# A change to a kernel

A Trainium2 kernel in Tile. Each change is traced through the code before it is run; then its result is given, and at the end why.

## The inputs

From the reference program:

~~~python
D_MODEL = 1024
BATCH = 1
SEQ = 2048
DEPTH = 1
D_INNER = D_MODEL
HEAD_DIM = 64
N_HEADS = D_INNER // HEAD_DIM
N_MIXERS = 2
GRID_W = 64
NA_ROWS = 8
NA_COLS = 16
NA_QBLOCK = 16
NA_KBLOCK = NA_QBLOCK + NA_COLS
DIL_PAIRS = ((128, 1), (512, 4), (2048, 16))
N_DIL_GROUPS = len(DIL_PAIRS)
RMS_EPS = 1e-6
NEG_INF = -1e30
kernel_name = "hybrid_natten_dilated_encoder"
_drawn_inputs = setup_inputs
def setup_inputs(seed: int = 0) -> dict:
    key = jax.random.key(seed)
    ks = jax.random.split(key, 10)
    f32 = jnp.float32
    n_in_a = 4 * D_INNER
    n_in_b = (3 * N_DIL_GROUPS + 1) * D_INNER
    return {
        "x": jax.random.normal(ks[0], (BATCH, SEQ, D_MODEL), f32),
        "norm_0": 1.0 + 0.02 * jax.random.normal(ks[1], (D_MODEL,), f32),
        "w_in_0": jax.random.normal(ks[2], (D_MODEL, n_in_a), f32) * D_MODEL ** -0.5,
        "rpb_0": 0.02 * jax.random.normal(ks[3], (N_HEADS, 2 * NA_ROWS - 1, 2 * NA_COLS - 1), f32),
        "w_out_0": jax.random.normal(ks[4], (D_INNER, D_MODEL), f32) * D_INNER ** -0.5,
        "norm_1": 1.0 + 0.02 * jax.random.normal(ks[5], (D_MODEL,), f32),
        "w_in_1": jax.random.normal(ks[6], (D_MODEL, n_in_b), f32) * D_MODEL ** -0.5,
        "w_out_1": jax.random.normal(ks[7], (D_INNER, D_MODEL), f32) * D_INNER ** -0.5,
        "norm_f": 1.0 + 0.02 * jax.random.normal(ks[8], (D_MODEL,), f32),
    }
def setup_inputs(seed=0):
    import zlib
    import numpy as np
    out = dict(_drawn_inputs(seed))
    spreads = {}
    factors = {'norm_0': 8.0, 'rpb_0': 24.106, 'norm_f': 8.985}
    for name, (base, spread) in spreads.items():
        noise = np.random.default_rng([zlib.crc32(name.encode()), seed]).standard_normal(out[name].shape)
        drawn = base * np.exp(spread * noise) if base else spread * noise
        out[name] = __import__('jax').numpy.asarray(drawn.astype(out[name].dtype))
    for name, factor in factors.items():
        out[name] = (out[name] * factor).astype(out[name].dtype)
    return out
~~~

## The kernel

This version passes the check below. Parts that the changes do not touch are left out, as marked.

~~~python
from contextlib import ExitStack
from types import SimpleNamespace
import numpy as np
import concourse.bass as bass
import concourse.tile as tile
from concourse import mybir
from concourse._compat import with_exitstack
from concourse.masks import make_identity
F32 = mybir.dt.float32
F32R = mybir.dt.float32r
BF16 = mybir.dt.bfloat16
I32 = mybir.dt.int32
AF = mybir.ActivationFunctionType
OP = mybir.AluOpType
PSUM = bass.MemoryType.PSUM
DRAM = bass.MemoryType.DRAM
S, D, H, HD = 2048, 1024, 16, 64
ROWS, GW, KH, KW = 32, 64, 8, 16
NK = D // 128
NU = 4 * D // 256
NP = H // 2
EPS = 1e-6
ROOT = (0.703952253, 2.38924456)
ROOT_K = 2 * (2 * ROOT[0]) ** 2
NF_SCALE = -2 * ROOT[0] * 0.375 * ROOT_K ** 2
NEG = -1e30
# ... lines 27 to 67 stand in the diff
    ctx.enter_context(tc.manual_schedule())
    dram = ctx.enter_context(tc.tile_pool(name="dram", bufs=1, space=DRAM))
    qd = [dram.tile([128, S], F32, name=f"qd{p}") for p in range(NP)]
    kd = [dram.tile([128, S], F32, name=f"kd{p}") for p in range(NP)]
    sgd = [dram.tile([128, S], F32, name=f"sgd{p}") for p in range(NP)]
    vd = [dram.tile([4, S, 128], F32, name=f"vd{u}") for u in range(2)]
    ogd = [dram.tile([128, 4, NP, 128], F32, name=f"ogd{T}") for T in range(4)]
# ... lines 75 to 81 left out
    one = ctx.enter_context(tc.tile_pool(name="one", bufs=1))
# ... lines 83 to 85 left out
    kp = pool("kp", 2)
# ... lines 87 to 89 left out
    def vh(shape, dt, nm):
# ... lines 91 to 93 left out
        return vhalf.pop(0)
    sp = pool("sp", 2)
    xp = pool("xp", 8)
    mkp = pool("mkp", 1)
    pt = pool("pt", 1)
    mp = pool("mp", 10)
    ep = pool("ep", 2)
# ... lines 101 to 105 left out
    rbp = pool("rbp", 3)
    tiny = ctx.enter_context(tc.tile_pool(name="tiny", bufs=6))
    banks = ctx.enter_context(tc.tile_pool(name="banks", bufs=8, space=PSUM))
    def bank(n, name):
        return banks.tile([128, n], F32, name=name, tag="bank")
# ... lines 111 to 113 left out
    for _ in range(8):
        nc.tensor.matmul(zp, z[:, :128], z, start=True, stop=True)
    ident = one.tile([128, 128], F32, name="ident")
# ... lines 117 to 123 left out
    g0 = one.tile([128, NK], F32, name="g0")
    accs = [one.tile([128, 512], F32, name=f"acc{i}") for i in range(2)]
# ... lines 126 to 139 left out
        kind, a, b = it
# ... lines 141 to 148 left out
    def use_item(it):
        kind, a, b = it
# ... lines 151 to 155 left out
        elif kind == "w":
            u, ph = a
# ... lines 158 to 191 left out
    def diagonal(c, home=ev, late=False):
# ... lines 193 to 227 left out
    for n, (k, j, ph, c) in enumerate(halves):
# ... lines 229 to 231 left out
    end = len(halves)
    items, seen = [], set()
    for n, (k, j, ph, c) in enumerate(halves):
# ... lines 235 to 242 left out
    runs = [0]
# ... lines 244 to 248 left out
        kind, a, b = it
# ... lines 250 to 266 left out
        for _ in range(n):
# ... lines 268 to 308 left out
    def give(kind, hp, c, t, bank_=False):
        while sum(e[1][0] in "kqg" for e in later) > 1:
# ... lines 311 to 313 left out
        to, at = (lambda o: lay(kind, o), of(kind, t)) if bank_ else (lambda o: o, t)
# ... lines 315 to 326 left out
    def group(w, a, c, n):
# ... lines 328 to 346 left out
        nc.scalar.activation(v, p, AF.Copy, scale=rth[:, t:t + 1] if t < 8 else 0.5)
# ... lines 348 to 354 left out
    def seven_products(us, c0, X1, also):
        seq = [(n, P) for n in range(len(us)) for P in order7]
        last = len(us) - 1
        A, F, B, U = {}, {}, {}, {}
        made, held = [0], []
        def load_w(n, f, home=raw):
# ... lines 361 to 374 left out
        def product(n, P):
# ... lines 376 to 380 left out
            for k in range(4):
                c = slice(k * 128, k * 128 + 128)
                for m in range(3):
                    nc.tensor.matmul(B[n, P], t[:, int(m == 2), c], x[k][int(m == 1)],
                                     start=P in (1, 6, 5) and k == 0 and m == 0, stop=k == 3 and m == 2,
                                     skip_group_check=True)
                    due(1)
        def keep(n, home=None):
            kind = us[n][0]
            U[n, 1] = home or ep([128, 512], F32, "p1")
            nc.scalar.activation(lay(kind, U[n, 1]), of(kind, B[n, 1]), AF.Copy)
# ... lines 392 to 395 left out
        def out_(n, a, c, P, u, then):
# ... lines 397 to 399 left out
            def scale():
# ... lines 401 to 461 left out
    def load_x(c0, f, k, to, cols=slice(0, 512)):
# ... lines 463 to 502 left out
    def load_s(q, *js):
        for j in js:
            if q in vsp:
# ... lines 506 to 508 left out
                for i, t in enumerate(W[q, b]):
# ... lines 510 to 513 left out
    def split_s(q, *js):
        for j in js:
# ... lines 516 to 519 left out
            split_to(h, l, VR.pop((q, j)).rearrange("p (k c) -> p k c", c=256), None)
    def part_of_values(p, X, P, i):
        o = slice(i * 128, i * 128 + 128)
        for k in range(4):
            x, w = X[uses[P][1]][k], [a[:, k % 2] for a in W[w_of[P][k // 2]]]
            for m, (a, b) in enumerate(((x[0], w[0]), (x[0], w[1]), (x[1], w[0]))):
                nc.tensor.matmul(p, a[:, o], b, start=P in (1, 6, 5) and k == 0 and m == 0, stop=k == 3 and m == 2,
                                 skip_group_check=True)
                due(1)
    def stage_one():
        us = [("k", j) for j in range(4)] + [(k, j) for j in range(4) for k in "qg"]
        X1 = {f: [(xs([128, 512], F32R, "h"), xs([128, 512], F32R, "l")) for _ in range(4)]
              for f in ("B11", "B21", "B22")}
# ... lines 533 to 539 stand in the diff
                 "T4": [(mp, 512)] * 2 + [(qp, 512)] * 2 + [(vh, 512)] * 4}
        def load(f, *ks):
            for k in ks:
                load_x(0, f, k, land[f][k])
        def split(f, t, ks, scale=None):
            for k in ks:
                if f[0] == "T":
                    X1.setdefault(f, []).append(tuple(place_of(a) for a in slots[f][2 * k:2 * k + 2]))
                split_to(*X1[f][k], land[t][k], gain(scale, k) if isinstance(scale, str) else scale)
# ... lines 549 to 553 left out
                nc.sync.dma_start(rows_in[t, j], xr[t * 128:t * 128 + 128, 512 * j:512 * j + 512])
        def square_rows(c, hs):
            for h in hs:
                t, j = 4 * c + h // 2, h % 2
                square(t, j, rows_in.pop((t, j)))
# ... lines 559 to 565 stand in the diff
                o = 512 * (b + h)
                nc.sync.dma_start(VS[f], wg[KINDS["v"] + 2 * u + a, :, o:o + 512])
        def value_sum(j, f):
            a, b, to, o = {"S1": ("A21", "A22", "A22", OP.add), "S3": ("A11", "A21", "A21", OP.subtract),
                           "S2": ("S1", "A11", "A11", OP.subtract), "S4": ("A12", "S2", "A12", OP.subtract)}[f]
            nc.vector.tensor_tensor(VS[to], VS[a], VS[b], o)
            VS[f] = s = VS[to]
            if f in vsd:
                store(("vs", f, j), 3, lambda: nc.sync.dma_start(vsd[f][j], s))
        def value_split(j, f):
            h, l = ev([128, 512], F32R, "vsh"), ev([128, 512], F32R, "vsl")
            split_to(h, l, VS[f], None)
            for i, s in enumerate((h, l)):
                store(("vs", f, j, i), 5, lambda i=i, s=s: nc.sync.dma_start(vsp[f][j, i], s.bitcast(F32)))
        def ask_rows(m):
            more_rows[m] = xp([128, 512], F32, "row"), xp([128, 512], F32, "row")
            for j in range(2):
                nc.sync.dma_start(more_rows[m][j], xr[(8 + m) * 128:(9 + m) * 128, 512 * j:512 * j + 512])
        def square_more(m):
            for j, t in enumerate(more_rows.pop(m)):
                square(8 + m, j, t)
        E, C = 6, 42
# ... lines 588 to 591 left out
        seven = seven_products(us, 0, X1, None)[2]
        made = [0]
        def forms(to):
            while made[0] <= min(to, len(seq) - 1):
                seven.form(*seq[made[0]])
                made[0] += 1
        todo = {}
        def on(i, f, *a):
            todo.setdefault(i, []).append((f, a))
        then = []
        def step(i):
            n, P = seq[i]
            seven.product(n, P)
            now, then[:] = then[:], []
# ... lines 606 to 612 stand in the diff
                f(*a)
        def first_values(k, ts=(0, 1, 2, 3)):
            x = X1["B%d1" % (k // 4 + 1)][k % 4]
            h, l = W[0, k // 2][0][:, k % 2], W[0, k // 2][1][:, k % 2]
            for m, (a, b) in enumerate(((x[0], h), (x[0], l), (x[1], h))):
                for t in ts:
                    if k == 0 and m == 0:
                        ps[t] = bank(512, "pv")
                    nc.tensor.matmul(ps[t], a[:, t * 128:t * 128 + 128], b, start=k == 0 and m == 0, stop=k % 4 == 3 and m == 2,
                                     skip_group_check=True)
                    due(1)
        def sums(*ks):
            for k in ks:
                a, b, c = land["x11"][k], land["x12"][k], land["x22"][k]
                nc.scalar.activation(b, b, AF.Copy, scale=gain("x12", k))
                nc.vector.scalar_tensor_tensor(c, c, gain("x22", k), b, op0=OP.mult, op1=OP.subtract)
                nc.vector.scalar_tensor_tensor(b, a, gain("x11", k), b, op0=OP.mult, op1=OP.subtract)
                nc.vector.scalar_tensor_tensor(a, a, gain("x11", k), c, op0=OP.mult, op1=OP.add)
        def sums4(*ks):
            for k in ks:
                d = land["x21"][k]
                nc.vector.scalar_tensor_tensor(d, d, gain("x21", k), land["x11"][k], op0=OP.mult, op1=OP.subtract)
        def first_out(n):
            kind, j = us[n]
            evac(kind, 2 * j, 0, seven.B[n, 2], then)
        parts_ = slice(0, 256), slice(256, 512)
        load_v0(0, 0, 0, cols=parts_[0], by=nc.scalar)
        load_x(0, "x11", 0, land["x11"][0], parts_[0])
        nc.scalar.activation(tiny.tile([128, 8], F32, name="t")[:, :1], ones[:, :1], AF.Sqrt)
        load_v0(0, 1, 0, cols=parts_[0])
        load_x(0, "x11", 0, land["x11"][0], parts_[1])
# ... lines 644 to 650 left out
        for n in range(2):
            seven.load(n, "A11", qp)
# ... lines 653 to 762 left out
        on(16, seven.sum, 1, "S4")
# ... lines 764 to 766 left out
        on(23, seven.scale_held)
        def ask_pair(a):
            spot = mkp([128, 3, 512], F32, "raw")
            for i, f in enumerate(("A21", "A22", "A11")):
                seven.load(a, f, lambda *_: spot[:, i])
        for a in (2, 4):
# ... lines 773 to 775 left out
            for f in ("A21", "A22", "A11"):
                on(d[1], seven.load, b, f)
            for i, n in ((2, a), (3, b)):
                on(d[i], seven.load, n, "A12")
            for i, n, f in ((4, a, "S1"), (4, a, "S2"), (5, b, "S1"), (5, b, "S2"), (6, a, "S3"), (7, b, "S3"), (8, a, "S4"), (9, b, "S4")):
                on(d[i], seven.sum, n, f)
        for n in range(E, len(us)):
            b = C + 7 * (n - E)
            d = (-9, -6 if n == E else -7, -7, -6, -5, -3)
            for f in ("A21", "A22", "A11"):
                on(b + d[0], seven.load, n, f)
            on(b + d[1], seven.load, n, "A12")
            for i, f in zip(d[2:], ("S1", "S2", "S3", "S4")):
                on(b + i, seven.sum, n, f)
# ... lines 790 to 793 left out
        for m in range(8):
            on(C + 5 * m, ask_rows, m)
            on(C + 5 * m + 4, square_more, m)
            if m % 4 == 3:
                on(C + 5 * m + 4, stats, 2 + m // 4)
        for j in range(4):
            on(C + 9 * j, value_rows, j)
            for d, f in ((3, "S1"), (4, "S3"), (5, "S2"), (6, "S4")):
                on(C + 9 * j + d, value_sum, j, f)
            for d, f in ((7, "S3"), (8, "S2")):
                on(C + 9 * j + d, value_split, j, f)
# ... lines 805 to 811 stand in the diff
                spot2 = mkp([128, 3, 512], F32, "spot")
                L2[f] = [spot2[:, k] for k in range(3)] + [lp([128, 512], F32, "land")]
            else:
                L2[f] = [(xp if f == "x21" else vh)([128, 512], F32, "land") for _ in range(4)]
# ... lines 816 to 820 left out
        def split2(f, x, *ks):
            for k in ks:
                X2.setdefault(f, []).append((xs([128, 512], F32R, "h"), xs([128, 512], F32R, "l")))
                split_to(*X2[f][k], L2[x][k], None)
        N = len(seq)
        on(N - 8, load_u1)
        on(N - 6, diagonal, 2, ev, True)
        on(N - 5, load_s, "S2", 0, 1)
        on(N - 4, spread_rstd, 2)
        on(N - 4, load_s, "S2", 2, 3)
        on(N - 3, load_s, "S3", 0, 1)
        on(N - 3, load_next, "x11")
        on(N - 1, diagonal, 3, ev, True)
        on(N - 1, load_s, "S3", 2, 3)
        for i in range(2 * E, N):
            step(i)
            forms(i + (4 if i < 17 else 5 if i < 33 else 6))
        def give_v(u, t, p, add):
            v = ev([128, 512], F32, "v")
            nc.vector.tensor_tensor(v, p, add, OP.add)
            nc.scalar.activation(v, v, AF.Copy, scale=rth[:, t:t + 1])
# ... lines 842 to 844 left out
        def late_value(P, i):
            if P in (6, 5):
                VB[P, i] = bank(512, "pv")
# ... lines 848 to 851 left out
            if P in (6, 7):
                U = U2 if P == 6 else U3
                U[i] = (ev if P == 6 else xp)([128, 512], F32, "u%d" % P)
                nc.vector.tensor_tensor(U[i], p, U1[i], OP.add)
            else:
                give_v(int(P != 3), i if P == 4 else 4 + i, p, {5: U3, 4: U1, 3: U2}[P][i])
        plan = {
# ... lines 859 to 874 left out
            (3, 0): [(split_v, 0, 0, 0), (split_v, 0, 1, 0), (load_next, "x12"), (load_v0, 0, 0, 2), (load_v0, 0, 1, 2)],
# ... lines 876 to 887 left out
    def stage_two():
        x12, x11, x21 = L2["x12"], L2["x11"], L2["x21"]
        x22 = [xp([128, 512], F32, "land") for _ in range(4)]
# ... lines 891 to 893 left out
        slots = {"T2": [(mp, 512)] * 8,
                 "T3": [(sp, 512)] * 2 + sixth[:5] + [(qp, 512)],
                 "T4": [(vh, 512)] * 4 + [(mp, 512)] * 2 + [sixth[5], (lp, 512)]}
        OW = {}
        def out_rows(k):
            def g():
                if k % 2:
                    spot = mkp([128, 3, 512], F32, "ow")
# ... lines 902 to 908 stand in the diff
            return g
        def out_sum(k, f):
            def g():
                a, b = {"T1": ("B12", "B11"), "T3": ("B22", "B12"), "T2": ("B22", "B11"), "T4": ("B21", "B22")}[f]
# ... lines 913 to 915 left out
        def out_split(k, f):
            def g():
# ... lines 918 to 920 left out
                for i, s in enumerate((h, l)):
                    store(("ow", f, k, i), 5, lambda i=i, s=s: nc.sync.dma_start(wod[f][:, k, i], s.bitcast(F32)))
            return g
        def o(k, *fs):
            return [(out_sum if f[0] == "+" else out_split)(k, "T" + f[-1]) for f in fs]
        sums_at = {}
        for k in range(4):
            n = 2 * k - 8
            for i, f in enumerate([out_rows(k), None, *o(k, "+1", "=1", "+3", "=3", "+2", "=2", "+4", "=4")]):
                if f:
                    sums_at[n + i // 7, i % 7] = f
        def also(n, i):
            if (n, i) in sums_at:
                sums_at[n, i]()
            if n == 0:
                if i == 0:
                    load_ahead()
                elif i == 1:
                    for f in load_bias(0, 0):
# ... lines 940 to 947 left out
        ahead, run, _ = seven_products(units_two, 2, X2, also)
        U1, U2, U3, B = {}, {}, {}, {}
        def half(to, ps, u):
            nc.vector.scalar_tensor_tensor(to, ps, 0.5, u, op0=OP.mult, op1=OP.add)
        def give_v(u, t, ps, add):
            v = ev([128, 512], F32, "v")
            half(v, ps, add)
# ... lines 955 to 957 left out
        def values_product(P, i):
            if P in (1, 6, 5):
                B[P, i] = bank(512, "pv")
                for Q in {1: (2,), 6: (7, 4), 5: (3,)}[P]:
                    B[Q, i] = B[P, i]
# ... lines 963 to 969 stand in the diff
            elif P == 6:
                U2[i] = ev([128, 512], F32, "u2")
                half(U2[i], ps, U1[i])
            elif P == 7:
                U3[i] = xp([128, 512], F32, "u3")
                half(U3[i], ps, U1[i])
            elif P == 5:
                give_v(1, 12 + i, ps, U3[i])
            elif P == 4:
                give_v(1, 8 + i, ps, U1[i])
# ... lines 980 to 985 left out
        def sum3(*ks):
            for k in ks:
                T3[k] = xs([128, 512], F32, "t3")
                nc.vector.tensor_tensor(T3[k], x22[k], x12[k], OP.subtract)
# ... lines 990 to 993 left out
        def sum1(*ks):
            for k in ks:
                nc.vector.tensor_tensor(x12[k], x12[k], x11[k], OP.subtract)
# ... lines 997 to 999 left out
        def form(f, x, *ks):
            for k in ks:
# ... lines 1002 to 1005 left out
                X2.setdefault(f, []).append((h, l))
                split_to(h, l, x[k], None)
        all4 = (0, 1, 2, 3)
        plan = {
            (1, 0): [(split_v, 0, 0, 2), (split_v, 0, 1, 2)],
            (1, 1): [(split_v, 0, 0, 3), (split_v, 0, 1, 3), (norm, "x12", x12, *all4)],
# ... lines 1012 to 1050 left out
    def projections():
        for n, (kind, j, ph, c) in enumerate(halves):
            state["half"] = n
            w = (KINDS[kind] + j, ph)
            for a in range(2):
# ... lines 1056 to 1064 left out
                consume(1)
                p = yield from group(w, a, c, n)
                state["event"] = clock[0]
                give(kind, 2 * j + a, c, p, True)
            state["done_halves"] = n + 1
# ... lines 1070 to 1077 stand in the diff
    def load_k(p, T):
        r0, r1 = KEY_ROWS[T]
# ... lines 1080 to 1088 stand in the diff
        def queries():
            QT[p, T] = qp([128, 512], F32, "q")
            nc.sync.dma_start(QT[p, T], qd[p][:, T * 512:T * 512 + 512])
        return queries
    def load_v(p, T):
        r0, r1 = KEY_ROWS[T]
        must(*[("v", p // 4, t) for t in range(r0 // 2, (r1 + 1) // 2)])
        rows = vd[p // 4][p % 4].rearrange("(k s) d -> k s d", s=8)[8 * r0:8 * r1]
        VT[p, T] = t = vp([128, 1024], F32, "vt").rearrange("p (s d) -> p s d", s=8)
        nc.sync.dma_start(t[:8 * (r1 - r0)], rows)
    def load_sg(p, T):
# ... lines 1100 to 1213 stand in the diff
        def keep():
            nc.sync.dma_start(ogd[T][:, :, slot(T, p)], og.rearrange("p (i q) -> p i q", i=4))
            written.add(("og", p, T))
            stored_at[p, T] = clock[0]
        store(("og", p, T), 4, keep)
    late = {}
    def late_loads():
        for j in range(2):
            nc.sync.dma_start(accs[j], bass.AP(tensor=nf.tensor, offset=nf.offset + 512 * j,
                                               ap=[[0, 128], [1, 512]]))
            store(("nf", j), 36, lambda j=j: nc.scalar.activation(accs[j], accs[j], AF.Copy, scale=float(D) ** 0.5 * NF_SCALE))
        late["nf"] = accs
    RES, G, Y = {}, {}, {}
    tiles = S // 128
    def og_ready(n):
        T = n // 4
        return all(("og", p, T) in written and clock[0] - stored_at[p, T] >= 12 for p in range(NP))
    def load_og(n):
        T, i = divmod(n, 4)
        must(*[("og", p, T) for p in range(NP)])
        G[n] = t = wp([128, NK, 128], F32, "ograw")
        nc.sync.dma_start(t, ogd[T][:, i])
    def load_res(n, j):
        RES[n, j] = rbp([128, 512], F32, "xr")
        nc.sync.dma_start(RES[n, j], x[n * 128:n * 128 + 128, 512 * j:512 * j + 512])
    def split_og(n):
        t = G[n]
        state["event"] = clock[0]
        h, l = wp([128, NK, 128], F32R, "gh"), wp([128, NK, 128], F32R, "gl")
        for j in range(2):
            s = slice(4 * j, 4 * j + 4)
            nc.scalar.activation(h[:, s], t[:, s], AF.Copy)
            nc.vector.tensor_tensor(l[:, s], t[:, s], h[:, s].bitcast(F32), OP.subtract)
        G[n] = [(h[:, i], l[:, i]) for i in range(NK)]
    squared = [0]
    def add_rows(n, j, ps):
        xr = RES.pop((n, j))
# ... lines 1251 to 1253 left out
        y, st = (raw if j and n < 1 else ev)([128, 512], F32, "y"), Y[n][1]
        Y[n][0][j] = y
        if n == tiles - 1:
            cut = [slice(0, 256), slice(256, 512)] if j else [slice(0, 512)]
# ... lines 1258 to 1280 left out
    def finish(n):
        y, st = Y[n]
# ... lines 1283 to 1303 left out
        def scale():
# ... lines 1305 to 1322 left out
    def run_roots(most=99):
        while roots and most and (roots[0][0] <= clock[0] or ended[0]):
            most -= 1
            _, n, root, scale, send = roots.pop(0)
            root()
            rooted.append((n, scale, send))
    def run_scales():
        while rooted:
            n, scale, send = rooted.pop(0)
# ... lines 1332 to 1348 left out
    def outputs():
# ... lines 1350 to 1353 left out
        def ahead(k, i=0):
# ... lines 1355 to 1362 left out
            ready["turn"] = k
# ... lines 1364 to 1366 left out
        for k, (n, j) in enumerate(turns_):
# ... lines 1368 to 1374 left out
            p = bank(512, "po")
            who = {slot(n // 4, q): q for q in range(NP)}
            for i in range(NK):
                gh, gl = G[n][i]
# ... lines 1379 to 1393 left out
            if j == 1:
                del G[n]
                finish(n)
    PAIRS = [(n, n + 1) for n in range(PLAIN, tiles - 2, 2)] + [(tiles - 1, tiles - 2)]
    LEADERS = 3
    A, F, B, U, V = {}, {}, {}, {}, {}
    TF = {}
    plain_of = {"B11": (0, 0), "B21": (1, 0), "B22": (1, 1)}
    def land(where, homes):
        for (f, k, i), h in zip(where, homes):
            TF.setdefault(f, [[None, None] for _ in range(4)])[k][i] = h
            nc.sync.dma_start(h.bitcast(F32), wod[f][:, k, i])
# ... lines 1406 to 1415 stand in the diff
        for f in ("A21", "A22"):
            load_rows_of(1, f, vh)
        for m in range(LEADERS):
            load_rest_of(m)
        land([("T2", k, i) for k in range(4) for i in range(2)], [a[k, 1] for k in range(4) for a in (woh, wol)])
        for f in ("A21", "A22"):
            load_rows_of(2, f, qp)
    def land_T4():
        land(parts7[17:], sixths() + [sp([128, 512], F32R, "t")])
    def load_rows_of(m, f, home=None):
        n, half = PAIRS[m][int(f[1]) - 1], int(f[2]) - 1
        T, i = divmod(n, 4)
        must(*[("og", p, T) for p in range(NP) if slot(T, p) // 4 == half])
        A[m, f] = (home or raw)([128, 512], F32, "raw")
        nc.sync.dma_start(A[m, f].rearrange("p (k q) -> p k q", k=4), ogd[T][:, i, 4 * half:4 * half + 4])
    def form_rows(m, P):
        src = A[m, uses[P][0]]
        F[m, P] = t = wp([128, 2, 512], F32R, "f")
        nc.scalar.activation(t[:, 0], src, AF.Copy)
        nc.vector.tensor_tensor(t[:, 1], src, t[:, 0].bitcast(F32), OP.subtract)
    def sum_rows(m, f):
        a, b, o = {"S1": ("A21", "A22", OP.add), "S2": ("S1", "A11", OP.subtract),
                   "S3": ("A11", "A21", OP.subtract), "S4": ("A12", "S2", OP.subtract)}[f]
        A[m, f] = xp([128, 512], F32, "s") if f in ("S1", "S2") else A[m, {"S3": "A21", "S4": "S2"}[f]]
        nc.vector.tensor_tensor(A[m, f], A[m, a], A[m, b], o)
    def load_rest_of(m):
        n = PAIRS[m][0]
        RES[n, 0] = rbp([128, 512], F32, "xr")
# ... lines 1444 to 1446 left out
    def second_p1(m, src):
        V[m] = rbp([128, 512], F32, "xp1")
        nc.scalar.activation(V[m], src, AF.Copy)
        add_rest(PAIRS[m][1], 1, V[m])
    def rows_product(m, P):
        n0, n1 = PAIRS[m]
        if P in (1, 6, 5):
            B[m, P] = bank(512, "py")
            for Q in {1: (2,), 6: (7, 4), 5: (3,)}[P]:
                B[m, Q] = B[m, P]
        t = F.pop((m, P))
        f = uses[P][1]
        for k in range(4):
            c = slice(k * 128, k * 128 + 128)
            xh, xl = TF[f][k]
            for i, (a, b) in enumerate(((0, xh), (0, xl), (1, xh))):
                nc.tensor.matmul(B[m, P], t[:, a, c], b, start=P in (1, 6, 5) and k == 0 and i == 0, stop=k == 3 and i == 2,
                                 skip_group_check=True)
# ... lines 1465 to 1488 left out
    def rows_by_seven():
        for f, (r, c) in plain_of.items():
            TF[f] = [(woh[4 * r + k, c], wol[4 * r + k, c]) for k in range(4)]
        E, LEAD = LEADERS, 5
# ... lines 1493 to 1538 left out
    amount += [(96 * (12 - len(units_two)) + 48 * PLAIN - sum(amount) - first - end_of_it) / (cycles - 25)] * (cycles - 25) + [end_of_it]
# ... lines 1540 to 1543 left out
    def feed(n, calm=0):
        credit[0] += n
        while credit[0] > 0 or credit[0] > -calm_debt and clock[0] - state["event"] < calm:
            if alive[0]:
                got = next(fill, None)
                if got is None:
                    alive[0] = False
                    continue
            else:
                got = next(outs, None)
                if got is None:
# ... lines 1555 to 1557 left out
            credit[0] -= got
            due(got)
    def later_loads(fs, lag, step):
        for k, f in enumerate(fs):
            store(("load",), lag + k * step, f)
    def all_loads():
        while any(e[1][0] == "load" for e in later):
            later.pop(0)[2]()
    def begin(m):
        all_loads()
        quiet[0] = False
        if m >= 1:
            later_loads([lambda: load_sg(*order[m - 1])], 1, 0)
        if m == cycles - 1:
            later_loads([land_first], 1.5, 0)
            later_loads([lambda f=f, i=i: load_rows_of(i, f) for i in ((2, 0, 1) if PLAIN <= 6 else (0, 1)) for f in ("A11", "A12")], 10, 0.5)
        if m == cycles:
            later_loads([land_rest], 4, 0)
        if m < cycles:
            later_loads([lambda: load_v(*order[m])], 4, 0)
# ... lines 1578 to 1588 stand in the diff
        feed(HEAD)
        if m:
            due_here = []
            quiet[0] = True
            if a < 12 and m > 8 and m % 2:
                normalise(2 * m - 1, True, lambda: due_here.append(split_rows() or consume(1, turn=True)))
# ... lines 1595 to 1600 left out
            for k in range(3):
                if m == 1 and k == 2:
                    pass
                elif a > 12 or not any(due_here) and (k < 1 or k < 2 and m > 8 and m % 2 == 0):
                    got = split_rows()
                    due_here.append(got)
                    if not got:
                        consume(1, turn=True)
                    elif a < 12 and m % 2 == 0 and len(items) - state["used"] == 8:
                        feed(a * 0.2)
                        consume(1, turn=True)
# ... lines 1612 to 1644 left out
def kernel(**inputs):
# ... lines 1646 to 1648 left out
    xp = x.reshape(4, 8, 8, 8, D).transpose(0, 2, 1, 3, 4).reshape(S, D)
# ... lines 1650 to 1664 left out
    args = [nc.dram_tensor(f"in_{n}_dram", a.shape, mybir.dt.from_np(a.dtype), kind="ExternalInput").ap()
            for n, a in arrays.items()]
    args.append(nc.dram_tensor("out_0_dram", (S, D), F32, kind="ExternalOutput").ap())
# ... lines 1668 to 1672 left out
~~~

## The check

Each version is built for the chip and then run in the instruction-level simulator with its race detector on. The run must end, and the outputs must be finite and agree with the reference within bounds. A version can fail by a data race, a semaphore race, a deadlock, NaN or inf, wrong values, a read of memory that it has not written, or a refusal by the build. The simulator fills memory that was never written with NaN and refuses most reads of bytes that still belong to an earlier tile. Tile gives a tile its slot at its first write; tiles of one tag take their slots in the order in which the code first writes them, while other ready work may be reordered; a deadlock over slots is found when the kernel is built. The race detector takes semaphore waits and drains, with what follows from them, as order. Queue order serves between TensorE's matmuls and transposes, except in the row-tile case below; on another engine it does not order a compute instruction's write after an earlier compute instruction's read, whatever the distance. It also counts as data races, when nothing orders them, two engines on one PSUM bank and 32-partition quadrant, reads included; two matmuls from different row tiles of one tiling mode into one bank and quadrant; and two Pool instructions in which different Q7 cores both read or both write the same 16 partitions, the cores being counted from each operand's start partition. A wait on an engine's compute instruction covers its earlier compute instructions. Most reads of SBUF or PSUM bytes last written under another tensor's name are refused, padding included.

## Change 1, to the kernel above

~~~diff
--- before.py
+++ after.py
@@ -27,41 +27,25 @@
 RES_BUFS, RES_EARLY = 3, 1
 PLAIN = 4
 KEY_ROWS = [(0, 11), (4, 19), (12, 27), (20, 32)]
-ROW_TYPE = [0, 1, 1, 2]
-TYPE_ROWS = [(0, 11), (-4, 11), (-4, 8)]
-GROUPS = [(0, 7), (2, 1), (4, 3), (6, 5)]
-FIRST = [0, 0, 1, 2, 3, 4, 5, 6]
-WIDE = [2, 3, 3, 3]
-BIAS = [(u1 - u0) * 80 for u0, u1 in TYPE_ROWS]
+HALF_ROWS = [[(0, 8), (0, 11)], [(0, 11), (4, 11)], [(0, 11), (4, 11)], [(0, 11), (4, 8)]]
+TABLES = {"mid": (8, 4, 11), "top": (0, 0, 8), "end": (28, 24, 8)}
+TABLE_AT = {"mid": 0, "top": 1056, "end": 1824}
 KINDS = {"q": 0, "k": 4, "v": 8, "g": 12}
 def bias_tables(rpb):
     out = []
-    for t, (u0, u1) in enumerate(TYPE_ROWS):
-        T = (0, 1, 3)[t]
-        got = []
-        for G in (1, 0):
-            qr, col, strip, kr, c = np.ogrid[T * 8:T * 8 + 8, :8, :WIDE[G], T * 8 + u0:T * 8 + u1, :8]
-            half = []
-            for g in GROUPS[G]:
-                qc = g * 8 + col
-                kc = (FIRST[g] + strip) * 8 + c
+    for q0, k0, n in TABLES.values():
+        for quad in range(2):
+            got = []
+            for g in range(4 * quad, 4 * quad + 4):
+                qr, col, j, kr, c = np.ogrid[q0:q0 + 4, :8, :3, k0:k0 + n, :8]
+                qc, kc = g * 8 + col, (g - 1 + j) * 8 + c
                 rs = np.clip(qr - KH // 2, 0, ROWS - KH)
                 cs = np.clip(qc - KW // 2, 0, GW - KW)
                 ok = (kr >= rs) & (kr < rs + KH) & (kc >= cs) & (kc < cs + KW)
                 b = rpb[:, np.clip(kr - qr + KH - 1, 0, 2 * KH - 2), np.clip(kc - qc + KW - 1, 0, 2 * KW - 2)]
-                half.append(np.where(ok, b, np.float32(NEG)).reshape(NP, 2, 64, -1))
-            got.append(np.concatenate(half, axis=2).transpose(0, 2, 1, 3).reshape(NP, 128, -1))
-        out += got
+                got.append(np.where(ok, b, np.float32(NEG)).reshape(NP, 2, 32, -1))
+            out.append(np.concatenate(got, axis=2).transpose(0, 2, 1, 3).reshape(NP, 128, -1))
     return np.concatenate(out, axis=2)
-def linear():
-    at, n = {}, 0
-    for strips in [(0,), (1, 2), (3, 4), (5, 6), (7,)]:
-        for s in range(2):
-            for strip in strips:
-                for g in range(max(strip - 1, 0), min(strip + 2, 8)):
-                    at[s, strip, g] = n
-                    n += 1
-    return at
 @with_exitstack
 def build(ctx, tc, x, xr, xt, wg, bias, w_out, n0, nf, out):
     nc = tc.nc
@@ -533,7 +517,7 @@
         spot = mkp([128, 3, 512], F32, "spot")
         land = {f: [p([128, n], F32, "land")[:, :512] for _ in range(4)]
                 for f, p, n in (("x22", xp, 512), ("x11", vh, 512))}
-        land["x12"] = [rbp([128, 512], F32, "land") for _ in range(2)] + [kp([128, 960], F32, "land")[:, :512] for _ in range(2)]
+        land["x12"] = [rbp([128, 512], F32, "land") for _ in range(2)] + [kp([128, 1024], F32, "land")[:, :512] for _ in range(2)]
         sixth = sixths()
         land["x21"] = [spot[:, k] for k in range(3)] + [lp([128, 512], F32, "land")]
         slots = {"T1": [(xs, 512)] * 8, "T2": [(mp, 512)] * 8, "T3": [(sp, 512)] * 2 + sixth,
@@ -559,7 +543,7 @@
         VS = {}
         def value_rows(j):
             spot = mkp([128, 3, 512], F32, "vs")
-            homes = [spot[:, k] for k in range(3)] + [kp([128, 960], F32, "vs")[:, :512]]
+            homes = [spot[:, k] for k in range(3)] + [kp([128, 1024], F32, "vs")[:, :512]]
             a, b = j % 2, j // 2
             for f, u, h in (("A21", 1, 0), ("A22", 1, 2), ("A11", 0, 0), ("A12", 0, 2)):
                 VS[f] = homes.pop()
@@ -606,7 +590,7 @@
             if i >= 2 * E:
                 seven.after(n, P, then)
             elif P == 1:
-                seven.keep(n, kp([128, 960], F32, "p1")[:, :512] if n > 3 else accs[n - 2] if n > 1 else None)
+                seven.keep(n, kp([128, 1024], F32, "p1")[:, :512] if n > 3 else accs[n - 2] if n > 1 else None)
             for f in now:
                 f()
             for f, a in todo.pop(i, ()):
@@ -805,7 +789,7 @@
         U1, U2, U3, VB = {}, {}, {}, {}
         def load_u1():
             for t in range(4):
-                U1[t] = accs[t] if t < 2 else ep([128, 512], F32, "u1") if t == 2 else kp([128, 960], F32, "u1")[:, :512]
+                U1[t] = accs[t] if t < 2 else ep([128, 512], F32, "u1") if t == 2 else kp([128, 1024], F32, "u1")[:, :512]
                 nc.sync.dma_start(U1[t], vu1[t])
         def load_next(f):
             if f == "x11":
@@ -902,7 +886,7 @@
                     homes = [spot[:, i] for i in range(3)]
                 else:
                     homes = [rbp([128, 512], F32, "ow") for _ in range(2)]
-                homes += [kp([128, 960], F32, "ow")[:, :512] for _ in range(4 - len(homes))]
+                homes += [kp([128, 1024], F32, "ow")[:, :512] for _ in range(4 - len(homes))]
                 for q, (r_, c_) in quarters.items():
                     OW[q] = homes.pop()
                     nc.sync.dma_start(OW[q], w_out[(4 * r_ + k) * 128:(4 * r_ + k + 1) * 128, c_ * 512:c_ * 512 + 512])
@@ -963,7 +947,7 @@
             ps = B[P, i]
             part_of_values(ps, X2, P, i)
             if P == 1:
-                U1[i] = ep([128, 512], F32, "u1") if i < 2 else kp([128, 960], F32, "u1")[:, :512]
+                U1[i] = ep([128, 512], F32, "u1") if i < 2 else kp([128, 1024], F32, "u1")[:, :512]
                 nc.scalar.activation(U1[i], ps, AF.Copy, scale=0.5)
             elif P == 2:
                 evac_v(0, 8 + i, ps)
@@ -1070,8 +1054,7 @@
     KT, VT, QT, EM, SG = {}, {}, {}, {}, {}
     stored_at = {}
     order = [(p, 0) for p in range(NP)] + [(p, T) for p in range(NP) for T in (1, 2)] + [(p, 3) for p in range(NP)]
-    pairs = [(p, T, (h, h + 1)) for p, T in order for h in (0, 2)]
-    N = len(pairs)
+    pairs = [(p, T, quad) for p, T in order for quad in range(2)]
     lastp = {T: p for p, T in order}
     def slot(T, p):
         return 7 if p == lastp[T] else p - (p > lastp[T])
@@ -1080,9 +1063,13 @@
         n = (r1 - r0) * GW
         must(*[("k", p, c) for c in range(r0 // 8, (r1 + 7) // 8)])
         def keys():
-            t = kp([128, 960], F32, "kt")
-            KT[p, T] = t.rearrange("p (r c) -> p r c", c=GW)
-            nc.sync.dma_start(t[:, :n], kd[p][:, r0 * GW:r1 * GW])
+            KT[p, T] = t = kp([128, 1024], F32, "kt")
+            lo, hi = 8 * (r0 > 0), 8 * (r1 < ROWS)
+            if not lo:
+                nc.gpsimd.memset(t[:, :8], 0.0)
+            if not hi:
+                nc.gpsimd.memset(t[:, 8 + n:16 + n], 0.0)
+            nc.sync.dma_start(t[:, 8 - lo:8 + n + hi], kd[p][:, r0 * GW - lo:r1 * GW + hi])
         return keys
     def load_q(p, T):
         must(("q", p, T))
@@ -1100,114 +1087,121 @@
         must(("g", p, T))
         SG[p, T] = sp([128, 512], F32, "sgt")
         nc.sync.dma_start(SG[p, T], sgd[p][:, T * 512:T * 512 + 512])
-    def load_bias(p, ty):
-        n = (TYPE_ROWS[ty][1] - TYPE_ROWS[ty][0]) * 8
-        a = sum(BIAS[:ty])
+    kinds_of = lambda T: {0: ("top", "mid"), 3: ("mid", "end")}.get(T, ("mid", "mid"))
+    def load_bias(p, T):
         fs = []
-        for w in (3 * n, 3 * n, 4 * n):
-            t = mp([128, 512], F32, "em")[:, :w]
-            EM.setdefault((p, ty), []).append(t)
-            fs.append(lambda t=t, a=a, w=w: nc.sync.dma_start(t, bias[p, :, a:a + w]))
-            a += w
-        i0, i1, e = EM[p, ty]
-        EM[p, ty] = [[e[:, :2 * n], e[:, 2 * n:]], [i0, i1]]
+        for kind in dict.fromkeys(kinds_of(T)):
+            w = 48 * TABLES[kind][2]
+            for quad in range(2):
+                t = mp([128, 528], F32, "em")[:, :w]
+                for half in range(2):
+                    if kinds_of(T)[half] == kind:
+                        EM[p, T, quad, half] = [t[:, :w // 2], t[:, w // 2:]]
+                o = TABLE_AT[kind] + quad * w
+                fs.append(lambda t=t, o=o, w=w: nc.sync.dma_start(t, bias[p, :, o:o + w]))
+        if T == 1:
+            for quad in range(2):
+                for half in range(2):
+                    EM[p, 2, quad, half] = EM[p, 1, quad, half]
         return fs
     X, PT, ST = {}, {}, {}
-    def score_places(cs, R):
-        at = {"order": [(C, s) for C in cs for s in range(2)]}
-        if cs[0] == 0 and 5 * R <= 512:
+    def keys_of(t, half, T):
+        u, n = HALF_ROWS[T][half]
+        return t.rearrange("p (s k) -> p s k", s=3)[:, :, 8 * u:8 * u + 8 * n]
+    def make_x():
+        for half in range(2):
+            for quad in range(2):
+                for s in range(2):
+                    X[quad, half, s] = t = xp([128, 512], F32, f"x{s}")[:, :360]
+                    if half == 0:
+                        nc.gpsimd.memset(t.rearrange("p (s k) -> p s k", s=3)[:, :, 64:], 0.0)
+    def clear_x():
+        for quad in range(2):
             for s in range(2):
-                b = bank(5 * R, f"s{s}")
-                at[0, s], at[1, s] = b[:, :2 * R], b[:, 2 * R:]
-        else:
-            for C, s in at["order"]:
-                at[C, s] = bank(R * WIDE[C], f"s{s}")
-        return at
+                nc.gpsimd.memset(X[quad, 1, s].rearrange("p (s k) -> p s k", s=3)[:, :, :32], 0.0)
     def scores(i, between=None):
-        p, T, cs = pairs[i]
+        p, T, quad = pairs[i]
         kt, qt = KT[p, T], QT[p, T]
-        r0, r1 = KEY_ROWS[T]
-        R = (r1 - r0) * 8
-        places = score_places(cs, R)
-        for C, s in places["order"]:
-            for h, g in enumerate(GROUPS[C]):
-                c0 = 8 * FIRST[g]
-                a = slice(s * 64, s * 64 + 64)
-                nc.tensor.matmul(places[C, s][h * 64:h * 64 + 64], qt[a, g * 64:g * 64 + 64],
-                                 kt[a, :r1 - r0, c0:c0 + 8 * WIDE[C]].rearrange("p r (s c) -> p s r c", c=8),
-                                 start=True, stop=True, skip_group_check=True)
-        got = [(C, [places[C, s] for s in range(2)]) for C in cs]
+        places = {}
+        for half, (u, n) in enumerate(HALF_ROWS[T]):
+            for s in range(2):
+                places[half, s] = bank(24 * n, f"s{s}")
+            for h in range(4):
+                g = 4 * quad + h
+                for s in range(2):
+                    a = slice(s * 64, s * 64 + 64)
+                    o = u * GW + 8 * g
+                    nc.tensor.matmul(places[half, s][h * 32:h * 32 + 32], qt[a, g * 64 + half * 32:g * 64 + half * 32 + 32],
+                                     kt[a, o:o + n * GW].rearrange("p (r c) -> p r c", c=GW)[:, :, :24]
+                                     .rearrange("p r (s c) -> p s r c", c=8),
+                                     start=True, stop=True, skip_group_check=True)
         ST[i] = st = tiny.tile([128, 12], F32, name="st")
-        for j, (C, pst) in enumerate(got):
-            X[i, C] = [xp([128, 512], F32, f"x{s}")[:, :R * WIDE[C]] for s in range(2)]
+        for half, (u, n) in enumerate(HALF_ROWS[T]):
+            xs_ = [keys_of(X[quad, half, s], half, T) for s in range(2)]
+            flat = lambda t: t.rearrange("p (s k) -> p s k", s=3)
             for s in range(2):
-                o = 2 * j + s
-                nc.vector.tensor_tensor_reduce(X[i, C][s], pst[s], EM[p, ROW_TYPE[T]][C > 0][s], -1.0, 1e38,
+                o = 2 * half + s
+                nc.vector.tensor_tensor_reduce(xs_[s], flat(places[half, s]), flat(EM[p, T, quad, half][s]), -1.0, 1e38,
                                                OP.add, OP.min, st[:, o:o + 1])
-            if between and j == 0:
+            if between and half == 0:
                 between()
             for s in range(2):
-                o = 2 * j + s
-                nc.scalar.activation(X[i, C][s], X[i, C][s], AF.Exp, bias=st[:, o:o + 1], scale=-1.0,
+                o = 2 * half + s
+                nc.scalar.activation(xs_[s], xs_[s], AF.Exp, bias=st[:, o:o + 1], scale=-1.0,
                                      accum_out=st[:, 4 + o:5 + o])
     def normalise(i, both=False, between=None):
         st = ST.pop(i)
         nc.vector.reciprocal(st[:, 8:12], st[:, 4:8])
-        for j, C in enumerate(pairs[i][2]):
+        _, T, quad = pairs[i]
+        for half in range(2):
             for s in range(2):
-                o = 8 + 2 * j + s
-                if both and j:
-                    nc.vector.tensor_scalar(X[i, C][s], X[i, C][s], st[:, o:o + 1], None, op0=OP.mult)
+                o = 8 + 2 * half + s
+                t = keys_of(X[quad, half, s], half, T)
+                if both and half:
+                    nc.vector.tensor_scalar(t, t, st[:, o:o + 1], None, op0=OP.mult)
                 elif both and s:
-                    nc.scalar.activation(X[i, C][s], X[i, C][s], AF.Copy, scale=st[:, o:o + 1])
+                    nc.scalar.activation(t, t, AF.Copy, scale=st[:, o:o + 1])
                 else:
-                    nc.gpsimd.tensor_scalar(X[i, C][s], X[i, C][s], st[:, o:o + 1], 1.0, op0=OP.mult, op1=OP.mult)
+                    nc.gpsimd.tensor_scalar(t, t, st[:, o:o + 1], 1.0, op0=OP.mult, op1=OP.mult)
         if between:
             between()
-    spots = linear()
     def turns(m):
         p, T = order[m]
         k = 8 * (KEY_ROWS[T][1] - KEY_ROWS[T][0])
         PT[m] = pt([128, 3072], F32, "pta")
-        t = PT[m].rearrange("p (n h c) -> p h n c", h=2, c=64)
-        ends = (6, 14, 22)
-        size = (6, 8, 8)
-        ph = {(b, h): bank(size[b] * 64, f"ph{h}") for b in range(3) for h in range(2)}
-        left = {(b, h): size[b] for b in range(3) for h in range(2)}
-        def copy(b, h):
-            o, i_ = t[:k, h, ends[b] - size[b]:ends[b]], ph[b, h][:k].rearrange("p (n c) -> p n c", c=64)
-            if h:
-                nc.vector.tensor_copy(o, i_)
-            else:
-                nc.scalar.activation(o, i_, AF.Copy)
-        group = {g: C for C in range(4) for g in GROUPS[C]}
-        home = lambda n: sum(n // 2 >= e for e in ends)
-        lists = [sorted((home(n), group[g] // 2, n, s, strip, g) for (s, strip, g), n in spots.items() if n % 2 == h) for h in range(2)]
-        for two in zip(*lists):
-            for h, (b, late_, n, s, strip, g) in enumerate(two):
-                q = slice(64 * h, 64 * h + 64)
-                o = (n // 2 - ends[b] + size[b]) * 64
-                at = (strip - FIRST[g]) * k
-                nc.tensor.transpose(ph[b, h][:k, o:o + 64], X[2 * m + late_, group[g]][s][q, at:at + k], ident[q, q])
-                left[b, h] -= 1
-            for b, h in sorted(left):
-                if left[b, h] == 0:
-                    left[b, h] = -1
-                    copy(b, h)
+        for b in range(3):
+            ph = [bank(512, f"ph{s}") for s in range(2)]
+            for quad in range(2):
+                for half in range(2):
+                    for turn in range(2):
+                        for s in range(2):
+                            h = s ^ turn
+                            q = slice(64 * h, 64 * h + 64)
+                            o = half * 256 + quad * 128 + h * 64
+                            at = (2 - b) * 120
+                            nc.tensor.transpose(ph[s][:k, o:o + 64], X[quad, half, s][q, at:at + k], ident[q, q])
+            for s in range(2):
+                o = PT[m][:k, (3 * s + b) * 512:(3 * s + b + 1) * 512]
+                if s:
+                    nc.vector.tensor_copy(o, ph[s][:k])
+                else:
+                    nc.scalar.activation(o, ph[s][:k], AF.Copy)
+        if order[m] == (NP - 1, 0):
+            clear_x()
     def values(m):
         p, T = order[m]
         k = 8 * (KEY_ROWS[T][1] - KEY_ROWS[T][0])
         o = bank(512, "o")
         vt = VT[p, T]
-        t = PT[m]
-        for C in range(4):
-            X.pop((2 * m + C // 2, C))
+        t = PT.pop(m)
         for strip in range(8):
             g0, g1 = max(strip - 1, 0), min(strip + 2, 8)
             for s in range(2):
-                n = spots[s, strip, g0]
+                b = g0 - strip + 1
+                at = t[:k, (3 * s + b) * 512 + g0 * 32:(3 * s + b) * 512 + g0 * 32 + 32]
+                moving = bass.AP(tensor=at.tensor, offset=at.offset, ap=[at.ap[0], [544, g1 - g0], [256, 2], [1, 32]])
                 nc.tensor.matmul(o[s * 64:s * 64 + 64, g0 * 64:g1 * 64], vt[:k, strip, s * 64:s * 64 + 64],
-                                 t[:k, n * 64:(n + g1 - g0) * 64], start=strip == 0, stop=strip == 7, skip_group_check=True)
+                                 moving, start=strip == 0, stop=strip == 7, skip_group_check=True)
         del VT[p, T]
         og = ev([128, 512], F32, "og")
         nc.vector.tensor_tensor(og, o, SG.pop((p, T)), OP.mult)
@@ -1406,10 +1400,10 @@
     parts7 = [(f, k, i) for f in ("T3", "T1", "T4") for k in range(4) for i in range(2)]
     def land_first():
         spot = mkp([128, 3, 512], F32R, "t")
-        land(parts7[:10], [spot[:, i] for i in range(3)] + [kp([128, 960], F32R, "t")[:, :512]] +
+        land(parts7[:10], [spot[:, i] for i in range(3)] + [kp([128, 1024], F32R, "t")[:, :512]] +
              [mp([128, 512], F32R, "t") for _ in range(4)] + [p([128, 512], F32R, "t") for p in (sp, lp)])
     def land_rest():
-        land(parts7[10:17], [kp([128, 960], F32R, "t")[:, :512]] + [mp([128, 512], F32R, "t") for _ in range(6)])
+        land(parts7[10:17], [kp([128, 1024], F32R, "t")[:, :512]] + [mp([128, 512], F32R, "t") for _ in range(6)])
         for f in ("A21", "A22"):
             load_rows_of(0, f, vh)
     def land_T2():
@@ -1578,11 +1572,12 @@
         if m + 1 < cycles:
             nx = order[m + 1]
             later_loads([load_q(*nx), load_k(*nx)], 7, 5)
-            if (nx[0], ROW_TYPE[nx[1]]) not in EM:
-                later_loads(load_bias(nx[0], ROW_TYPE[nx[1]]), 3, 1.5)
+            if (*nx, 0, 0) not in EM:
+                later_loads(load_bias(*nx), 3, 1.5)
     stage_one()
     stage_two()
     attending[0] = True
+    make_x()
     for m in range(cycles + 1):
         a = amount[m] - 8
         begin(m)
~~~

### Trace

1. The hunks, in order.
- Constants and `bias_tables`: tables per kind and quad, 4 query rows, 3 strips; `linear()` goes.
- Seven `kp` tiles grow from 960 to 1024 columns; the `[:, :512]` views stay.
- `pairs` becomes `(p, T, quad)`.
- `keys()`: `kt` gains 8 pad columns each side, with two Pool memsets.
- `load_bias`: `mp` tiles of 528 columns, 4 for T = 0 and 3, 2 for T = 1, none for T = 2.
- `make_x`, `clear_x`: eight lasting `xp` tiles, zeroed in parts by Pool.
- `scores`: four banks `places[half, s]`, 32-partition outputs.
- `normalise`: works on `keys_of` views.
- `turns`: banks `ph[s]`, two per `b`; transposes pick `h = s ^ turn`.
- `values`: a hand-built moving pattern over `PT`.
- `begin`: the `EM` test is rekeyed; `make_x()` runs before the loop.

2. Do the tables match `TABLE_AT`? A quad holds 2 heads × 3 strips × 8n = 48n columns. "mid" gives 2 × 528 = 1056 and "top" 2 × 384 = 768, so "end" starts at 1824. For T = 0, half 1, queries 4–7 use keys 0–10, the same offset −4 as "mid" (8, 4, 11). For T = 3, half 0 has queries 24–27 with keys 20–30. Half 1 has queries 28–31 with keys 20 + 4 = 24 to 31, as in "end". For g = 0, j = 0, `kc` is negative, and for g = 7, j = 2 it is at least 64; `ok` masks both. Offsets and masks agree.

3. Is every column of `kt` that `scores` reads written? The last column read ends at `u*64 + 56 + (n-1)*64 + 24`.
- T = 0: memset `[:8]`, DMA 8 to 720; the read ends at 56 + 640 + 24 = 720.
- T = 1: DMA 0 to 976; the read ends at 256 + 56 + 640 + 24 = 976. The outer slice ends at 1016, inside 1024.
- T = 3: DMA 0 to 776, memset 776 to 784; the read ends at 256 + 56 + 448 + 24 = 784.

All three end exactly on the written edge. The source for T = 2 runs from 760 to 1736, and for T = 3 from 1272 to 2048, inside `kd`.

4. Is every column of `X` that the transposes read written? They read `at:at + k` in strips of 120.
- T = 0, k = 88: half 0 writes 0–64 and `make_x` zeroes 64–120; half 1 writes 0–88.
- T = 1 and 2, k = 120: half 0 writes 0–88, and 88–120 stays zero; half 1 writes 32–120, and `clear_x` zeroes 0–32 at the end of `turns(7)`, where `order[7] == (7, 0)`.
- T = 3, k = 96: half 0 writes 0–88 with zeros above; half 1 writes 32–96.

Coverage is complete. The lines that order `scores` against `turns` are left out.

5. Pool neighbours: the memsets and the `tensor_scalar` of `normalise` all start at partition 0 and span 128. Each core therefore touches its own 16 partitions in every instruction, and the Q7 rule of the check is not met. All these operands lie in SBUF, which is legal for Pool.

6. Row tiles in `scores`: `a = slice(s * 64, s * 64 + 64)` sets the row tile and `places[half, s]` sets the bank. Every matmul into one bank comes from row tile 64s. The four values of `h` land on quadrants 0, 32, 64 and 96. The Trainium skill, "TensorE: Matmul & The Clock Gate", gives tile positions at 0/32/64/96 taken from the operands' start partitions, so the output at 96 is a listed position. The width is 24 × 11 = 264 columns, under 512, and the moving pattern is 3 × 11 × 8 = 264. One bank, one row tile: this place closes.

7. Row tiles in `turns`: does one bank receive both? The line is `nc.tensor.transpose(ph[s][:k, o:o + 64], X[quad, half, s][q, at:at + k], ident[q, q])` with `q = slice(64 * h, 64 * h + 64)`. First trips, m = 0, b = 0, quad 0, half 0, k = 88:
- turn 0, s 0: h 0, rows 0–63, into `ph[0][:88, 0:64]`.
- turn 0, s 1: h 1, rows 64–127, into `ph[1][:88, 64:128]`.
- turn 1, s 0: h 1, rows 64–127, into `ph[0][:88, 64:128]`.
- turn 1, s 1: h 0, rows 0–63, into `ph[1][:88, 0:64]`.

The first and third instructions write `ph[0]`, quadrants 0 to 2, from row tiles 0 and 64, with the same operand shapes. A middle trip (quad 1, half 0) repeats this at columns 128 and 192, and the last (b = 2, quad 1, half 1) at 384 and 448.

8. What orders those two? The removed block keyed the banks `ph[b, h]`, so each row tile had its own bank, and that separation goes with it. Any waits these transposes carry are on the writers of `X` and on the bank's earlier reader, never on the earlier transpose's completion. The copy out of `ph[s]` follows all sixteen transposes. Only queue order remains, which the check does not accept across row tiles. The Trainium skill, "PSUM — Partial Sum Buffer", states that different row tiles cannot use one bank at the same time, that software must synchronise them, and that disjoint columns of one bank and quadrant still collide. Alternating `s` puts one instruction between the pair, but distance is not a wait. This is a PSUM bank race, met in the first call of `turns`.

9. `values`: does the moving pattern find the right blocks? A column of `ph` is `half*256 + quad*128 + h*64` plus the partition within `q`, which equals `half*256 + g*32`. Strip index j = 2 − b gives strip = g + 1 − b, so `b = g0 - strip + 1`. The step 544 = 512 + 32 advances b and g together. Strip 0 starts at b = 1 with g 0–1. Strip 7 starts at b = 0 with g 6–7. For strip 6, s = 1, the read ends at 5 × 512 + 224 + 256 + 32 = 3072, the tile's edge. Later dims stay within the partition's row. `start=strip == 0` clears only the quadrants of its own `s`. The arithmetic holds.

10. Space and slots: `kp` grows by 2 × 256 bytes and `mp` by 10 × 64 bytes per partition; the total cannot be formed from the printed lines. `xp` has 8 slots for 8 tiles. `mp` has 10 slots, and two T = 0 bias sets need 8. At the end, 4 bias tiles plus the 4 of `land_first` make 8, and `land_rest` brings the landings to 10 once the bias is released. The body of `for f in load_bias(0, 0):` is left out, so the fourth bias tile in stage two is not traced.

11. Weighing: indices, coverage and masks close in steps 2 to 6 and 9. A refusal over space or slots would come earlier, but no printed line shows one. The race of steps 7 and 8 is present on every schedule, since it follows from the bank and row tile of each transpose. The version is expected to build and then fail with a data race on `ph[0]`, between the `h = 0` and `h = 1` transposes of `turns(0)`.

Verdict before the run: it fails with a data race (chance of passing: 10 in 100).

### Result

The version failed with a data race.

~~~text
PsumBankConflict: PSUM bank conflict (core 0): PE WRITE(ph0_5404) and the earlier PE WRITE(ph0_5404) both use PSUM bank 5, partitions 0-31, and nothing orders them: the earlier instruction is PE instruction #2547 and engine PE is only synchronized with PE instructions through #2506. PSUM collision: two Tensor Engine matmuls from different row tiles (stationary operands at SBUF partitions 0 and 64, tiling mode 64x128) write the same PSUM bank quadrant (partitions 0-87 and 0-87) without ordering. The PE array runs different row tiles of one tiling mode concurrently; on trn2 this is NRT error 1004 (PSUM_COLLISION) at 4 or more fp32 columns per matmul and silently wrong sums at 1-2 columns.
Prior Instruction I-5406 :  PE Matmult wait:S[Pool_49]>=29 out=[dt.float32@ph0_5404_set:[[512, 88], [1, 64]]] in=[dt.float32@ident_163_set:[[128, 64], [1, 64]], dt.float32@x0_5203_set+240:[[512, 64], [1, 88]]] start_tensor_calc=True stop_tensor_calc=True is_transpose=True tile_size=(64, 128) tile_position=(0, 0) 
Current Instruction I-5408 :  PE Matmult out=[dt.float32@ph0_5404_set+64:[[512, 88], [1, 64]]] in=[dt.float32@ident_163_set+8256:[[128, 64], [1, 64]], dt.float32@x0_5203_set+33008:[[512, 64], [1, 88]]] start_tensor_calc=True stop_tensor_calc=True is_transpose=True tile_size=(64, 128) tile_position=(64, 0) 
~~~

## Trying a fix

Steps 7 and 8 found it: `ph0_5404` takes I-5406 at `tile_position=(0, 0)` and I-5408, columns from 64, at (64, 0). A bank per `h` restores the separation; the copy must then scatter its eight blocks to the layout that `values` reads.

~~~diff
--- before.py
+++ after.py
@@ -1170,21 +1170,22 @@
         k = 8 * (KEY_ROWS[T][1] - KEY_ROWS[T][0])
         PT[m] = pt([128, 3072], F32, "pta")
+        t = PT[m].rearrange("p (s b n h c) -> p b h s n c", s=2, b=3, n=4, h=2, c=64)
         for b in range(3):
-            ph = [bank(512, f"ph{s}") for s in range(2)]
+            ph = [bank(512, f"ph{h}") for h in range(2)]
             for quad in range(2):
                 for half in range(2):
-                    for turn in range(2):
-                        for s in range(2):
-                            h = s ^ turn
+                    for s in range(2):
+                        for h in range(2):
                             q = slice(64 * h, 64 * h + 64)
-                            o = half * 256 + quad * 128 + h * 64
+                            o = s * 256 + half * 128 + quad * 64
                             at = (2 - b) * 120
-                            nc.tensor.transpose(ph[s][:k, o:o + 64], X[quad, half, s][q, at:at + k], ident[q, q])
-            for s in range(2):
-                o = PT[m][:k, (3 * s + b) * 512:(3 * s + b + 1) * 512]
-                if s:
-                    nc.vector.tensor_copy(o, ph[s][:k])
+                            nc.tensor.transpose(ph[h][:k, o:o + 64], X[quad, half, s][q, at:at + k], ident[q, q])
+            for h in range(2):
+                o = t[:k, b, h]
+                i_ = ph[h][:k].rearrange("p (s n c) -> p s n c", s=2, n=4, c=64)
+                if h:
+                    nc.vector.tensor_copy(o, i_)
                 else:
-                    nc.scalar.activation(o, ph[s][:k], AF.Copy)
+                    nc.scalar.activation(o, i_, AF.Copy)
         if order[m] == (NP - 1, 0):
             clear_x()
~~~

Each bank now receives one row tile, and its eight blocks of 64 columns fill 512. With `n = 2 * half + quad`, the copy lands at `(3 * s + b) * 512 + half * 256 + quad * 128 + h * 64`, as before. Two banks per `b` remain, so slots and space do not move. New risks are the copies' three free dimensions and interleaved writes, which the removed copy also had; a fault hidden later, in the order of the lasting `X` tiles, weighs more. Chance of passing: 82 in 100.

The patched version passed the check.

The run confirms that one row tile per bank clears the race, and that the copies and `values` agree on the layout in the simulator; the patched version was not run on a chip. The patch cures the fault with two banks per `b` as before, and gives up only the contiguous copy destination. The forecast reads "which the removed copy also had": true of the interleaved writes of the copy that change 1 removed; that copy had two free dimensions, not three.

## Why change 1 failed

The rule, in the message and in the Trainium skill, "PSUM — Partial Sum Buffer": two row tiles of one tiling mode may not write one bank and quadrant at once, and software must order them. Before the change, `ph[b, h]` gave each bank one row tile, so queue order was enough. Message and skill page agree on error 1004 from four fp32 columns up; these writes span 64, so a chip would be exposed too (not run).

The trace in hindsight. Steps 7 and 8 decided it and hold. Step 1 miscounts: the diff widens nine `kp` calls from 960 to 1024 columns, eight with a `[:, :512]` view and the key tile `kt`, not seven; nothing later rests on that count. Steps 4 and 10 rested partly on left-out lines: the order of `scores` against `turns`, the space total, and the fourth bias tile in stage two. The failing version built and ran as far as `turns`, which settles space and slots. The patched version differs only inside `turns` and passed, so the simulator bears out the coverage, Pool and indexing findings of steps 2 to 6 and 9.

To carry over. When a change rekeys the PSUM banks of matmuls or transposes whose operands start at different partitions, such as 0 and 64, list the row tile of every write into each bank. A bank and quadrant written from two row tiles of one tiling mode needs a wait or an explicit drain between the writes; disjoint columns or another matmul or transpose in between give no order.
